# A change to a kernel

A Trainium2 kernel in raw Bass. Each change is traced through the code before it is run; then its result is given, and at the end why.

## The inputs

From the reference program:

~~~python
D_MODEL = 1024
BATCH = 1
SEQ = 1024
DEPTH = 2
N_A_LAYERS = DEPTH // 2
N_B_LAYERS = DEPTH - N_A_LAYERS
CHUNK = 128
SGU_WIDTH = D_MODEL
SGU_GROUPS = 8
SGU_GROUP_DIM = SGU_WIDTH // SGU_GROUPS
HEAD_DIM = 64
N_Q_HEADS = D_MODEL // HEAD_DIM
N_KV_HEADS = 4
Q_PER_KV = N_Q_HEADS // N_KV_HEADS
WINDOW = 128
BLOCK = WINDOW
D_FF = ((8 * D_MODEL // 3 + 255) // 256) * 256
CONV_WIDTH = 3
EPS = 1e-6
kernel_name = "yoco_gmlp_swa_sink_convffn"
_drawn_inputs = setup_inputs
def setup_inputs(seed: int = 0) -> dict:
    key = jax.random.key(seed)
    ks = jax.random.split(key, 20)
    def nrm(k, shape, scale):
        return jax.random.normal(k, shape, jnp.float32) * scale
    def gain(k, shape):
        return 1.0 + 0.1 * jax.random.normal(k, shape, jnp.float32)
    qd = N_Q_HEADS * HEAD_DIM
    return {
        "x": nrm(ks[0], (BATCH, SEQ, D_MODEL), 1.0),
        "a_norm": gain(ks[1], (N_A_LAYERS, D_MODEL)),
        "a_w_in": nrm(ks[2], (N_A_LAYERS, D_MODEL, 2 * SGU_WIDTH), D_MODEL ** -0.5),
        "a_v_norm": gain(ks[3], (N_A_LAYERS, SGU_WIDTH)),
        "a_w_s": nrm(ks[4], (N_A_LAYERS, SGU_GROUPS, CHUNK, CHUNK), CHUNK ** -0.5),
        "a_b_s": gain(ks[5], (N_A_LAYERS, SGU_GROUPS, CHUNK)),
        "a_w_out": nrm(ks[6], (N_A_LAYERS, SGU_WIDTH, D_MODEL), SGU_WIDTH ** -0.5),
        "f_norm": gain(ks[7], (DEPTH, D_MODEL)),
        "f_w_in": nrm(ks[8], (DEPTH, D_MODEL, 2 * D_FF), D_MODEL ** -0.5),
        "f_conv_w": nrm(ks[9], (DEPTH, CONV_WIDTH, 2 * D_FF), CONV_WIDTH ** -0.5),
        "f_conv_b": nrm(ks[10], (DEPTH, 2 * D_FF), 0.02),
        "f_w_out": nrm(ks[11], (DEPTH, D_FF, D_MODEL), D_FF ** -0.5),
        "kv_norm": gain(ks[12], (D_MODEL,)),
        "w_kv": nrm(ks[13], (D_MODEL, 2 * N_KV_HEADS * HEAD_DIM), D_MODEL ** -0.5),
        "k_norm": gain(ks[14], (HEAD_DIM,)),
        "b_norm": gain(ks[15], (N_B_LAYERS, D_MODEL)),
        "b_w_q": nrm(ks[16], (N_B_LAYERS, D_MODEL, qd), D_MODEL ** -0.5),
        "b_q_norm": gain(ks[17], (N_B_LAYERS, HEAD_DIM)),
        "b_sinks": nrm(ks[18], (N_B_LAYERS, N_Q_HEADS), 1.0),
        "b_w_o": nrm(ks[19], (N_B_LAYERS, qd, D_MODEL), qd ** -0.5),
    }
def setup_inputs(seed=0):
    import zlib
    import numpy as np
    out = dict(_drawn_inputs(seed))
    spreads = {}
    factors = {'f_conv_b': 3.245, 'k_norm': 3.597, 'b_norm': 3.514, 'b_q_norm': 3.514, 'b_sinks': 8.0}
    for name, (base, spread) in spreads.items():
        noise = np.random.default_rng([zlib.crc32(name.encode()), seed]).standard_normal(out[name].shape)
        drawn = base * np.exp(spread * noise) if base else spread * noise
        out[name] = __import__('jax').numpy.asarray(drawn.astype(out[name].dtype))
    for name, factor in factors.items():
        out[name] = (out[name] * factor).astype(out[name].dtype)
    return out
~~~

## The kernel

This version passes the check below. Parts that the changes do not touch are left out, as marked.

~~~python
from contextlib import ExitStack
import concourse.bass as bass
from concourse import mybir
P = 128
D = 1024
T = 1024
KT = D // P
NCH = T // P
HALF = T // 2
HD = 64
NKV = 4
QPK = 4
# ... lines 13 to 44 left out
def step_outs(n):
    o = (2 * n + 4) % (2 * KT)
    return [(o // KT, o % KT), (o // KT, o % KT + 1)]
class Count:
    def __init__(self, start=0):
        self.start, self.n, self.i, self.stride, self.first = start, 0, None, 0, 0
# ... lines 51 to 53 left out
    def now(self, off=0):
        v = self.start + self.n + off
        return v if self.i is None else self.i * self.stride + v
    def some(self):
        return self.i is not None or self.start + self.n > 0
    def enter(self, i, stride, first=0):
        self.start, self.n = self.start + self.n - first * stride, 0
        self.i, self.stride, self.first = i, stride, first
    def leave(self, trips):
        assert self.n == self.stride, (self.n, self.stride)
        self.start += self.stride * (trips + self.first)
        self.n, self.i = 0, None
def build(nc, x_t, w_av, w_au, w_ao, w_f_in, w_f_out, w_kv, w_q, w_o, w_s, b_s, params, out_t):
    ctx = ExitStack()
    with ctx:
# ... lines 69 to 79 left out
        small = sb("small", [P, 8, 32], F32)
# ... lines 81 to 87 left out
        v_sb = sb("v_sb", [P, NCH, D], F32, region)
        wst = sb("wst", [P, 8, 2, P], F32R, region)
        bs_bc = sb("bs_bc", [P, 8, P], F32, region)
        vn_hi = sb("vn_hi", [P, NCH, P], F32R, region)
        vn_lo = sb("vn_lo", [P, NCH, P], F32R, region)
# ... lines 93 to 103 left out
        q_sb = sb("q_sb", [P, NKV, NCH, QPK * HD], F32, region)
        k_sb = sb("k_sb", [P, NCH, NKV * HD], F32, region)
        vv_sb = sb("vv_sb", [P, NCH, NKV * HD], F32, region)
# ... lines 107 to 111 left out
        kdup = sb("kdup", [P, NCH, 2, HD], F32, part)
        kT_hi = sb("kT_hi", [P, T], F32R, part)
        kT_lo = sb("kT_lo", [P, T], F32R, part)
        vd_hi = sb("vd_hi", [P, NCH, 2, HD], F32R, part)
        vd_lo = sb("vd_lo", [P, NCH, 2, HD], F32R, part)
# ... lines 117 to 194 left out
        qT_done = sem("qT_done")
        lg_full = sem("lg_full")
        lg_done = sem("lg_done")
# ... lines 198 to 201 left out
        pT_full = sem("pT_full")
# ... lines 203 to 212 left out
        def _(sp):
# ... lines 214 to 229 left out
            def looped(first, trips, body, strides):
                with sp.Fori(first, first + trips) as i:
                    for c, st in zip(use, strides):
                        c.enter(i, st, first)
# ... lines 234 to 276 left out
        def _(pool):
# ... lines 278 to 329 left out
            blk = Count()
            def probabilities(n):
                b0 = 1 if n == 0 else 0
                pool.wait_ge(den_done, blk.add())
                p = lg[:, n % 2, :, b0:2, :].rearrange("p h b s -> p h (b s)")
                nc.gpsimd.tensor_tensor(p, p, small[:, 4 + n % 2, 16:20].unsqueeze(2)
                                        .broadcast_to([P, QPK, P * (2 - b0)]), ALU.mult).then_inc(p_done, 1)
            with pool.Fori(0, NKV) as j:
                blk.enter(j, NCH)
                for n in range(NCH):
                    probabilities(n)
                blk.leave(NKV)
            h_odd(h_hi_f, h_lo_f)
        @block.scalar
        def _(act):
# ... lines 345 to 357 left out
            def root(norm, half):
                c = slice(4 * half, 4 * half + 4)
                act.wait_ge(rec_done, 2 * norm + half + 1)
                nc.scalar.activation(small[:, 2, c], small[:, 3, c], ACT.Sqrt).then_inc(root_done, 1)
# ... lines 362 to 383 left out
            def loop(first, trips, counts, body):
                with act.Fori(first, first + trips) as i:
                    for c, st in counts:
                        c.enter(i, st, first)
# ... lines 388 to 413 left out
            nc.scalar.activation(small[:, 2, 0:NCH], small[:, 3, 0:NCH], ACT.Sqrt).then_inc(vr_root, 1)
# ... lines 415 to 517 left out
                                    (silus, 2), (hi_n, 2), (out_blocks, 4)], body)
                act.wait_ge(out_full[3], out_blocks.now())
                split(s1)
                up_tap(0, PAIRS - 1)
                split(s2)
                product_upper(0)
                up_tap(1, PAIRS - 1)
                product_upper(1)
                out_blocks.add(4)
            ffn(0)
            def f_ready(half, k):
                act.wait_ge(out_free[k % 4], OUTS_F // 4 - 4 + 2 * half + k // 4 + 1)
            def kv_late():
                act.wait_ge(out_full[3], OUTS_F // 4)
                split_scaled(1)
            norm_halves(2, h_hi_b, f_ready, lambda: split_scaled(0), kv_late)
            heads = Count()
            def head_squares(s):
                if heads.some():
                    act.wait_ge(hms_done, heads.now())
                nc.scalar.activation(nrm[:, 0:2, :].rearrange("p a n -> p (a n)"), flat(4 * s, 4),
                                     ACT.Square).then_inc(hsq_done, 1)
            def head_root():
                act.wait_ge(hms_done, heads.add())
                nc.scalar.activation(small[:, 2, :], small[:, 3, :], ACT.Sqrt).then_inc(hroot, 1)
            split_pair(0, split_scaled)
            head_squares(0)
            head_root()
            split_pair(1, split_scaled)
            nc.scalar.activation(vv_sb[:, :, :].rearrange("p n c -> p (n c)"), flat(4, 4),
                                 ACT.Copy).then_inc(cols_free[1], 1)
            def q_body(i):
                for s in range(2):
                    split_pair(s, split_scaled)
                    head_squares(s)
                    head_root()
            loop(0, 2, [(use[0], 2), (use[1], 2), (cols[0], 1), (cols[1], 1), (heads, 2), (halves, 2)], q_body)
            blk = Count()
            grp = Count()
            o_outs = Count(OUTS_F // 4)
            act.wait_ge(cols_free[0], 1 + COLS_ALL)
            act.wait_ge(cols_free[1], 1 + COLS_ALL)
            act.wait_ge(gain_ready, 1)
            def q_upper(j, n):
                nc.scalar.activation(q2[:, :, 0, :],
                                     q_sb[:, bass.ds(j, 1), n, :].rearrange("p a (h d) -> p (a h) d", d=HD),
                                     ACT.Copy).then_inc(q2_hi_done, 1)
            def q_copy(off):
                act.wait_ge(qT_full, blk.now(off))
                nc.scalar.activation(qT[:, :, :].rearrange("p h t -> p (h t)"), flat(6, 1),
                                     ACT.Copy).then_inc(qT_done, 1)
            def p_upper(m):
                st = slice(1 if m == 0 else 0, 2)
                act.wait_ge(pT_full, blk.now(-1))
                nc.scalar.activation(pT_hi[:, st, :], banks[:, 2 + st.start:4, :],
                                     ACT.Copy).then_inc(pT_hi_done, 1)
            def o_upper(m):
                act.wait_ge(o_full, blk.now(-1))
                o_ps = banks[:, 7, :].rearrange("p (m e t) -> p m e t", m=2, e=2)
                for e in range(2):
                    last = nc.scalar.activation(o_hi[e * HD:(e + 1) * HD, :, m * P:(m + 1) * P],
                                                o_ps[e * HD:(e + 1) * HD, :, e, :], ACT.Copy)
                last.then_inc(o_hi_done, 1)
            def v_upper(j, part):
                t = slice(4 * part, 4 * part + 4)
                nc.scalar.activation(vd_hi[:, t, :, :], twice(vv_sb[:, t, bass.ds(j * HD, HD)]),
                                     ACT.Copy).then_inc(vd_hi_done, 1)
            def core(j, first):
                nc.scalar.activation(kdup[:, :, :, :], twice(k_sb[:, :, bass.ds(j * HD, HD)]),
                                     ACT.Copy).then_inc(kdup_done, 1)
                q_upper(j, 0)
                if not first:
                    p_upper(6)
                act.wait_ge(kT_full, grp.add())
                nc.scalar.activation(kT_hi[:, :], flat(0, 2), ACT.Copy,
                                     scale=small[:, 5, 0:1]).then_inc(kT_hi_done, 1)
                q_copy(1)
                v_upper(j, 0)
                q_upper(j, 1)
                if not first:
# ... lines 598 to 616 stand in the diff
                    if not first:
                        if n < 6:
                            o_outs.add()
                        if n == 4:
                            act.wait_ge(out_full[1], o_outs.now(-1))
                            split(0)
                        if n == 6:
                            act.wait_ge(out_full[1], o_outs.now())
                            split(1)
                    if n >= 6:
                        o_outs.add()
                    blk.add()
            core(0, True)
            loop(1, NKV - 1, [(use[0], 1), (use[1], 1), (blk, NCH), (grp, 1), (o_outs, NCH)],
                 lambda j: core(j, False))
            p_upper(6)
            o_upper(6)
            blk.add()
            p_upper(7)
            o_upper(7)
            def b_ready(half, k):
                act.wait_ge(out_free[k % 2], BANKS_B[0] - KT + 4 * half + k // 2 + 1)
            def f_late():
                act.wait_ge(out_full[1], BANKS_B[1] - 2)
                split(0)
            norm_halves(3, h_hi_f, b_ready, lambda: split(2), f_late)
            ffn(1)
        @block.vector
        def _(dve):
            use = [Count() for _ in range(RING)]
            steps = Count()
            def link(ins):
                ins.then_inc(dve_step, 1)
                dve.wait_ge(dve_step, steps.add())
            def split(slot):
                dve.wait_ge(w_hi_done[slot], use[slot].add())
                nc.vector.tensor_tensor(w_lo[:, slot, :], w_raw[:, slot, :], w_hi[:, slot, :].bitcast(F32),
                                        ALU.subtract).then_inc(w_ready[slot], 1)
            def refine(r, root, mean, tmp):
                link(nc.vector.tensor_tensor(tmp, root, root, ALU.mult))
                link(nc.vector.scalar_tensor_tensor(out=tmp, in0=tmp, scalar=-0.5, in1=mean,
                                                    op0=ALU.mult, op1=ALU.mult))
                link(nc.vector.scalar_tensor_tensor(out=r, in0=tmp, scalar=1.5, in1=root,
                                                    op0=ALU.add, op1=ALU.mult))
            def add_square(norm, half, k):
                j = 7 * half + k - 1
                dve.wait_ge(sq_done, 16 * norm + 8 * half + k + 1)
                if j:
                    dve.wait_ge(sq_added, ADDED[norm] + j)
                nc.vector.tensor_tensor(acc[:, half, :], acc[:, half, :], sqs[:, j % 2, :],
                                        ALU.add).then_inc(sq_added, 1)
            def mean_square(norm, half):
                c = slice(4 * half, 4 * half + 4)
                dve.wait_ge(ms_full, 2 * norm + half + 1)
                link(nc.vector.tensor_scalar(small[:, 1, c], banks[:, R_BANK[half], 0:4], 1.0 / D, EPS,
                                             ALU.mult, ALU.add))
                nc.vector.reciprocal(small[:, 3, c], small[:, 1, c]).then_inc(rec_done, 1)
            def diagonals(norm, half):
                c = slice(4 * half, 4 * half + 4)
                dve.wait_ge(root_done, 2 * norm + half + 1)
                refine(small[:, 2, c], small[:, 2, c], small[:, 1, c], small[:, 3, c])
                nc.vector.tensor_tensor(acc[:, half, :].rearrange("p (b t) -> p b t", t=P),
                                        ident[:, :].unsqueeze(1).broadcast_to([P, 4, P]),
                                        small[:, 2, c].unsqueeze(2).broadcast_to([P, 4, P]),
                                        ALU.mult).then_inc(diag_done, 1)
            def h_scaled(norm, half, k, gain):
                if k == 0:
                    dve.wait_ge(r_full, 2 * norm + half + 1)
                t = 8 * half + k
                if t >= 2:
                    dve.wait_ge(h_ready[k % 2], 8 * norm + t // 2)
                x, r = xT[:, k, half * HALF:(half + 1) * HALF], banks[:, R_BANK[half], :]
                if gain is None:
                    nc.vector.tensor_tensor(h_f[:, k % 2, :], r, x, ALU.mult).then_inc(h_f32, 1)
                else:
                    nc.vector.scalar_tensor_tensor(out=h_f[:, k % 2, :], in0=x,
                                                   scalar=par[:, gain + k:gain + k + 1], in1=r,
                                                   op0=ALU.mult, op1=ALU.mult).then_inc(h_f32, 1)
            def h_lower(norm, half, k, h_hi, h_lo):
# ... lines 696 to 730 left out
            def loop(first, trips, counts, body):
                with dve.Fori(first, first + trips) as i:
                    for c, st in counts:
                        c.enter(i, st, first)
# ... lines 735 to 756 left out
            def v_body(i):
                for s in range(2):
# ... lines 759 to 764 left out
                    link(nc.vector.tensor_reduce(small[:, 0, bass.ds(cb * NCH, NCH)], v_sq, AX_X, ALU.add))
            loop(0, 2, [(use[0], 2), (use[1], 2), (cols[0], 1), (cols[1], 1), (steps, 4)], v_body)
            link(nc.vector.tensor_reduce(small[:, 1, 0:NCH], small[:, 0, :].rearrange("p (c n) -> p n c", n=NCH),
                                         AX_X, ALU.add))
            link(nc.vector.tensor_scalar(small[:, 1, 0:NCH], small[:, 1, 0:NCH], 1.0 / D, EPS, ALU.mult, ALU.add))
            nc.vector.reciprocal(small[:, 3, 0:NCH], small[:, 1, 0:NCH]).then_inc(vr_rec, 1)
            dve.wait_ge(vr_root, 1)
            refine(small[:, 2, 0:NCH], small[:, 2, 0:NCH], small[:, 1, 0:NCH], small[:, 3, 0:NCH])
            g_n = Count()
            dve.wait_ge(bs_landed, 16)
            def normalised(g, n):
                vf = nrm[:, 0, :].rearrange("p (n c) -> p n c", c=P)
                nc.vector.tensor_tensor(vf, v_sb[:, :, bass.ds(g * P, P)],
                                        small[:, 2, 0:NCH].unsqueeze(2).broadcast_to([P, NCH, P]),
# ... lines 779 to 782 left out
            def mixed(g, s):
# ... lines 784 to 790 left out
                link(nc.vector.tensor_tensor(m, m, bs_bc[:, bass.ds(g, 1), :].broadcast_to([P, NCH, P]), ALU.add))
# ... lines 792 to 870 left out
                    product(0, i - 1)
                    split(s2)
                    product_lower(0)
                    product(1, i - 1)
                    split(s0)
                    product_lower(1)
                    gate_taps(0, i)
                    split(s1)
                    gate_taps(1, i)
                    split(s2)
                    add_pair_outs(0)
                    split(s0)
                    add_pair_outs(1)
                loop(1, PAIRS - 1, [(use[0], 2), (use[1], 2), (use[2], 2), (tap_n[0], 2), (tap_n[1], 2),
                                    (hi_n, 2), (lo_n, 2), (steps, 4)] + [(c, 4) for c in outs], body)
                split(s1)
                product(0, PAIRS - 1)
                split(s2)
                product_lower(0)
                product(1, PAIRS - 1)
                product_lower(1)
            ffn(0)
            norm_halves(2, h_hi_b, h_lo_b, None, lambda dt: add_out(dt % 4, dt, 0),
                        lambda dt: add_out(dt % 4, dt, 1), lambda: split(0), lambda: split(1))
            heads = Count()
            def head_norm(s, dst):
                n = heads.add()
                dve.wait_ge(hsq_done, n)
                link(nc.vector.tensor_reduce(small[:, 1, :],
                                             nrm[:, 0:2, :].rearrange("p a (h d) -> p (a h) d", d=HD),
                                             AX_X, ALU.add))
                link(nc.vector.tensor_scalar(small[:, 1, :], small[:, 1, :], 1.0 / HD, EPS, ALU.mult, ALU.add))
                nc.vector.reciprocal(small[:, 3, :], small[:, 1, :]).then_inc(hms_done, 1)
                dve.wait_ge(hroot, n)
                refine(small[:, 2, :], small[:, 2, :], small[:, 1, :], small[:, 3, :])
                nc.vector.tensor_tensor(dst, flat(4 * s, 4).rearrange("p (h d) -> p h d", d=HD),
                                        small[:, 2, :].unsqueeze(2).broadcast_to([P, NCH * QPK, HD]),
                                        ALU.mult).then_inc(cols_free[s], 1)
            split(0)
            split(1)
            head_norm(0, k_sb[:, :, :].rearrange("p n (h d) -> p (n h) d", d=HD))
            split(0)
            split(1)
            def q_body(i):
                for s in range(2):
                    split(0)
                    split(1)
                    head_norm(s, q_sb[:, bass.ds(i * 2 + s, 1), :, :]
                              .rearrange("p a n (h d) -> p (a n h) d", d=HD))
            loop(0, 2, [(use[0], 2), (use[1], 2), (heads, 2), (steps, 10)], q_body)
            nc.vector.scalar_tensor_tensor(out=small[:, 5, 0:1], in0=par[:, COL_QG:COL_QG + 1],
                                           scalar=float(HD) ** -0.5, in1=par[:, COL_KG:COL_KG + 1],
                                           op0=ALU.mult, op1=ALU.mult).then_inc(gain_ready, 1)
            dve.wait_ge(gain_ready, 1)
            dve.wait_ge(consts_done, 7)
            blk, grp = Count(), Count()
            sinks = small[:, 5, 4:8]
            top, negm, sink_arg = small[:, 4, 0:4], small[:, 6, 0:4], small[:, 6, 4:8]
            sums, sink_exp = small[:, 7, 0:4], small[:, 7, 4:8]
            def q_lower(j, n, off):
                dve.wait_ge(q2_hi_done, blk.now(off))
                nc.vector.tensor_tensor(q2[:, :, 1, :],
                                        q_sb[:, bass.ds(j, 1), n, :].rearrange("p a (h d) -> p (a h) d", d=HD),
                                        q2[:, :, 0, :].bitcast(F32), ALU.subtract).then_inc(q2_ready, 1)
            def p_lower(m):
                st = slice(1 if m == 0 else 0, 2)
                dve.wait_ge(pT_hi_done, blk.now(-1))
                nc.vector.tensor_tensor(pT_lo[:, st, :], banks[:, 2 + st.start:4, :],
                                        pT_hi[:, st, :].bitcast(F32), ALU.subtract).then_inc(pT_ready, 1)
            def o_lower(m):
                dve.wait_ge(o_hi_done, blk.now(-1))
                o_ps = banks[:, 7, :].rearrange("p (m e t) -> p m e t", m=2, e=2)
                for e in range(2):
                    part = slice(e * HD, (e + 1) * HD)
                    last = nc.vector.tensor_tensor(o_lo[part, :, m * P:(m + 1) * P], o_ps[part, :, e, :],
                                                   o_hi[part, :, m * P:(m + 1) * P].bitcast(F32), ALU.subtract)
                last.then_inc(o_ready, 1)
            def v_lower(j, part, n):
                t = slice(4 * part, 4 * part + 4)
                dve.wait_ge(vd_hi_done, n)
                nc.vector.tensor_tensor(vd_lo[:, t, :, :], twice(vv_sb[:, t, bass.ds(j * HD, HD)]),
                                        vd_hi[:, t, :, :].bitcast(F32), ALU.subtract).then_inc(vd_ready, 1)
            def add_step_outs(n):
                for half, dt in step_outs(n):
                    add_out(dt % 2, dt, half)
            vds = Count()
            def core(j, first):
                q_lower(j, 0, 1)
                if not first:
                    p_lower(6)
                nc.vector.tensor_copy(sinks, par[:, bass.ds(j * QPK + COL_SINK, QPK)])
                for h in range(QPK):
                    last = nc.vector.tensor_scalar(bias_j[:, h, :, :], dist[:, :, :],
                                                   slopes[:, bass.ds(j * QPK + h, 1)], None, ALU.mult)
                last.then_inc(bias_done, 1)
                dve.wait_ge(kT_hi_done, grp.add())
                nc.vector.scalar_tensor_tensor(out=kT_lo[:, :], in0=flat(0, 2), scalar=small[:, 5, 0:1],
                                               in1=kT_hi[:, :].bitcast(F32), op0=ALU.mult,
                                               op1=ALU.subtract).then_inc(kT_ready, 1)
                if not first:
                    add_step_outs(0)
                v_lower(j, 0, vds.add())
# ... lines 973 to 983 stand in the diff
                    for h in range(QPK):
                        last = nc.vector.tensor_tensor_reduce(
                            lg[:, n % 2, h, b0:2, :].rearrange("p b s -> p (b s)"),
                            banks[:, h // 2, h % 2 * 256:h % 2 * 256 + P * (2 - b0)],
                            bias_j[:, h, b0:2, :].rearrange("p b s -> p (b s)"),
                            1.0, sinks[:, h:h + 1], ALU.add, ALU.max, top[:, h:h + 1])
                    last.then_inc(lg_done, 1)
# ... lines 991 to 1004 stand in the diff
                    if not first:
                        if n == 4:
                            split(0)
                        if n == 6:
                            split(1)
                    blk.add()
            core(0, True)
            loop(1, NKV - 1, [(use[0], 1), (use[1], 1), (blk, NCH), (grp, 1), (steps, 2 * NCH), (vds, 2),
                              (outs[0], NCH), (outs[1], NCH)], lambda j: core(j, False))
            p_lower(6)
            add_step_outs(0)
            o_lower(6)
            blk.add()
            p_lower(7)
            add_step_outs(1)
            o_lower(7)
            norm_halves(3, h_hi_f, h_lo_f, COL_F_NORM + KT, nothing,
                        lambda dt: add_out(dt % 2, dt, 1), lambda: split(2), lambda: split(0))
            ffn(1)
            for half in range(2):
                for dt in range(KT):
                    add_out(dt % 4, dt, half)
        @block.tensor
        def _(pe):
            use = [Count() for _ in range(RING)]
            def loop(first, trips, counts, body):
                with pe.Fori(first, first + trips) as i:
                    for c, st in counts:
                        c.enter(i, st, first)
                    body(i)
                    for c, st in counts:
                        c.leave(trips)
            def mean(norm, half, added):
                pe.wait_ge(sq_added, added)
                for t in range(4):
                    mm = nc.tensor.matmul(banks[:, R_BANK[half], t:t + 1], acc[:, half, t * P:(t + 1) * P],
                                          ones[:, 0:1], start=True, stop=True)
                mm.then_inc(ms_full, 1)
            def spread(norm, half):
                pe.wait_ge(diag_done, 2 * norm + half + 1)
                nc.tensor.matmul(banks[:, R_BANK[half], :], ones[:, :], acc[:, half, :], start=True,
                                 stop=True).then_inc(r_full, 1)
            def h_wait(norm, half, k):
                pe.wait_ge(h_ready[k % 2], 8 * norm + 4 * half + k // 2 + 1)
            def three(out, w_h, w_l, m_h, m_l, start, stop, **kw):
                nc.tensor.matmul(out, w_h, m_h, start=start, stop=False, **kw)
                nc.tensor.matmul(out, w_h, m_l, start=False, stop=False, **kw)
                return nc.tensor.matmul(out, w_l, m_h, start=False, stop=stop, **kw)
            cols = [Count(1), Count(1)]
            def columns(s, h_hi, h_lo, norm=None, then=None):
                pe.wait_ge(cols_free[s], cols[s].now())
                for half in range(2):
                    for kh in range(2):
                        if half == 0:
                            pe.wait_ge(w_ready[kh], use[kh].add())
                        for n in range(4 * half, 4 * half + 4):
                            bank, c0 = 4 * s + n // 2, n % 2 * 256
                            for k4 in range(4):
                                k = 4 * kh + k4
                                if norm is not None and n % 4 == 0:
                                    h_wait(norm, half, k)
                                mm = three(banks[:, bank, c0:c0 + 256],
                                           h_hi[:, k, n * P:(n + 1) * P], h_lo[:, k, n * P:(n + 1) * P],
                                           w_hi[:, kh, k4 * 256:(k4 + 1) * 256], w_lo[:, kh, k4 * 256:(k4 + 1) * 256],
                                           k == 0 and n % 2 == 0, k == KT - 1, skip_group_check=True)
                        if half:
                            mm.then_inc(cols_full[s] if kh else cols_half, 1)
                        if then and (half, kh) == (0, 0):
                            then()
                cols[s].add()
            tiles = [Count(), Count()]
            def rows(slot, s, h_hi, h_lo):
                pe.wait_ge(w_ready[slot], use[slot].add())
                if tiles[s].some():
                    pe.wait_ge(tile_free[s], tiles[s].now())
                for half in range(2):
                    tok = slice(half * HALF, (half + 1) * HALF)
                    for k in range(KT):
                        mm = three(banks[:, 2 * s + half, :], w_hi[:, slot, k * P:(k + 1) * P],
# ... lines 1084 to 1132 left out
            def mix(g):
# ... lines 1134 to 1137 left out
                for n in range(NCH):
# ... lines 1139 to 1149 left out
                mix(i * 2 + 2)
                rows(1, 1, h_hi_a, h_lo_a)
            loop(0, 3, [(use[0], 1), (use[1], 1), (tiles[0], 1), (tiles[1], 1), (g_n, 2)], u_body)
            mix(7)
            pe.wait_ge(mix_free, KT)
            def o_tile(s, y_wait):
                pe.wait_ge(w_ready[s], use[s].add())
                for b in (2 * s, 2 * s + 1):
                    if outs[b].some():
                        pe.wait_ge(out_free[b], outs[b].now())
                for k in range(KT):
                    if y_wait:
                        pe.wait_ge(y_ready, k + 1)
                    for half in range(2):
                        tok = slice(half * HALF, (half + 1) * HALF)
                        mm = three(banks[:, 4 + 2 * s + half, :], w_hi[:, s, k * P:(k + 1) * P],
                                   w_lo[:, s, k * P:(k + 1) * P], h_hi_a[:, k, tok], h_lo_a[:, k, tok],
                                   k == 0, k == KT - 1)
                        if k == KT - 1:
                            mm.then_inc(out_full[2 * s + half], 1)
                outs[2 * s].add()
                outs[2 * s + 1].add()
            o_tile(0, True)
            o_tile(1, False)
            def o_body(i):
                o_tile(0, False)
                o_tile(1, False)
            loop(1, 3, [(use[0], 1), (use[1], 1)] + [(c, 1) for c in outs], o_body)
            pairs = Count()
            s0, s1, s2 = FFN_SLOTS
            def ffn(norm, then):
                first_rows(norm, (s0, s1), h_hi_f, h_lo_f, then)
                rows(s2, 0, h_hi_f, h_lo_f)
                rows(s0, 1, h_hi_f, h_lo_f)
                def body(i):
                    rows(s1, 0, h_hi_f, h_lo_f)
                    rows(s2, 1, h_hi_f, h_lo_f)
                    pe.wait_ge(c_ready, pairs.add(2))
                    pair_outs(s0, c_hi_f, c_lo_f)
                    pair_outs(s1, c_hi_f, c_lo_f)
                    rows(s2, 0, h_hi_f, h_lo_f)
                    rows(s0, 1, h_hi_f, h_lo_f)
                loop(1, PAIRS - 1, [(use[0], 2), (use[1], 2), (use[2], 2), (tiles[0], 2), (tiles[1], 2),
                                    (pairs, 2)] + [(c, 4) for c in outs], body)
                pe.wait_ge(c_ready, pairs.add(2))
                pe.wait_ge(w_ready[s1], use[s1].add())
                pe.wait_ge(w_ready[s2], use[s2].add())
            def tail_out(half, dt):
                pair_out(dt % 4, (s1, s2)[dt // 4], dt % 4, half, c_hi_f, c_lo_f)
            def norm_beside(norm, out, at):
                for dt in range(KT):
                    out(1, dt)
                    if dt == at:
                        mean(norm, 0, ADDED[norm] + 7)
                    if dt == at + 2:
                        spread(norm, 0)
                mean(norm, 1, ADDED[norm] + 14)
            for half in range(2):
                mean(1, half, ADDED[1] + 16)
            for half in range(2):
                spread(1, half)
            ffn(1, lambda: None)
            for dt in range(KT):
                tail_out(0, dt)
            norm_beside(2, tail_out, 1)
            columns(0, h_hi_b, h_lo_b, 2, lambda: spread(2, 1))
            columns(1, h_hi_b, h_lo_b)
            def q_body(i):
                columns(0, h_hi_b, h_lo_b)
                columns(1, h_hi_b, h_lo_b)
            loop(0, 2, [(use[0], 2), (use[1], 2), (cols[0], 1), (cols[1], 1)], q_body)
            pe.wait_ge(cols_free[0], cols[0].now())
            pe.wait_ge(cols_free[1], cols[1].now())
            pe.wait_ge(consts_done, 2)
            blk, grp = Count(), Count()
            def q_transpose(off):
                pe.wait_ge(q2_ready, blk.now(off))
                for h in range(QPK):
                    mm = nc.tensor.transpose(banks[:, 6, h * P:(h + 1) * P],
# ... lines 1229 to 1238 stand in the diff
                    nc.tensor.matmul(to, qT[:, h, :], kT_hi[:, k0:k0 + 256], start=True, stop=False)
                    mm = nc.tensor.matmul(to, qT[:, h, :], kT_lo[:, k0:k0 + 256], start=False, stop=True)
                mm.then_inc(lg_full, 1)
            def weighted(m, wait_o):
                pe.wait_ge(pT_ready, blk.now(-1))
                if wait_o:
                    pe.wait_ge(o_ready, blk.now(-2))
                if m in (0, 4):
                    pe.wait_ge(vd_ready, grp.now() * 2 - (1 if m == 0 else 0))
                keys = (1,) if m == 0 else (0, 1)
                for b in keys:
                    v = m - 1 + b
                    mm = three(banks[:, 7, :], vd_hi[:, v, :, :].rearrange("p a d -> p (a d)"),
                               vd_lo[:, v, :, :].rearrange("p a d -> p (a d)"),
                               pT_hi[:, b, :], pT_lo[:, b, :], b == keys[0], b == 1)
                mm.then_inc(o_full, 1)
            def p_transpose(m):
                pe.wait_ge(p_done, blk.now())
                for b in ((1,) if m == 0 else (0, 1)):
                    for h in range(QPK):
                        mm = nc.tensor.transpose(banks[:, 2 + b, h * P:(h + 1) * P],
                                                 lg[:, m % 2, h, b, :], ident[:, :])
                mm.then_inc(pT_full, 1)
            def attn_out(half, dt):
                pair_out(dt % 2, dt // 4, dt % 4, half, o_hi, o_lo)
            def step_out(n, which):
                half, dt = step_outs(n)[which]
                if which == 0:
                    if n == 0 or n == 6:
                        slot = 1 if n == 0 else 0
                        pe.wait_ge(w_ready[slot], use[slot].add())
                    if n == 6:
                        pe.wait_ge(o_ready, blk.now(-2))
                    if n == 2:
                        pe.wait_ge(o_ready, blk.now(-2))
                attn_out(half, dt)
            def core(j, first):
                if not first:
                    step_out(0, 0)
                    pe.wait_ge(lg_done, blk.now())
                pe.wait_ge(kdup_done, grp.add())
                for n in range(NCH):
                    mm = nc.tensor.transpose(banks[:, n // 4, n % 4 * P:(n % 4 + 1) * P],
                                             kdup[:, n, :, :].rearrange("p a d -> p (a d)"), ident[:, :])
# ... lines 1283 to 1301 stand in the diff
                        p_transpose(n - 1)
                    blk.add()
            core(0, True)
            loop(1, NKV - 1, [(use[0], 1), (use[1], 1), (blk, NCH), (grp, 1), (outs[0], NCH), (outs[1], NCH)],
                 lambda j: core(j, False))
            step_out(0, 0)
            weighted(6, True)
            p_transpose(7)
            step_out(0, 1)
            blk.add()
            step_out(1, 0)
            step_out(1, 1)
            weighted(7, True)
            blk.add()
            pe.wait_ge(o_ready, blk.now(-2))
            norm_beside(3, attn_out, 3)
            ffn(3, lambda: spread(3, 1))
            for half in range(2):
                for dt in range(KT):
                    tail_out(half, dt)
def kernel(**inputs):
    import numpy as np
    import concourse.bacc as bacc
    from concourse.bass_utils import run_bass_kernel_spmd
    a = {k: np.asarray(v) for k, v in inputs.items()}
    def by_features(w):
        return w.reshape(KT, P, -1, P).transpose(2, 1, 0, 3).reshape(-1, P, HB)
    def by_columns(w):
        return w.reshape(2, 4, P, -1, 256).transpose(3, 0, 2, 1, 4).reshape(-1, P, HB)
    def by_inputs(w):
        return w.reshape(-1, 2, P, 2, 512).transpose(0, 3, 2, 1, 4).reshape(-1, P, HB)
    def per_tile(g):
        return g.reshape(-1, P).T
    conv = [per_tile(c) for layer in range(2) for c in (*a["f_conv_w"][layer], a["f_conv_b"][layer])]
    params = np.concatenate(
        [per_tile(a["a_norm"]), per_tile(a["f_norm"]), per_tile(a["kv_norm"]), per_tile(a["b_norm"]),
         per_tile(a["a_v_norm"]), np.tile(a["b_q_norm"].reshape(HD, 1), (2, 1)),
         np.tile(a["k_norm"].reshape(HD, 1), (2, 1)), np.tile(a["b_sinks"].reshape(1, -1), (P, 1)), *conv], 1)
    w_in = a["a_w_in"][0]
    arrays = {
        "x_t": a["x"][0].T,
        "w_av": by_columns(w_in[:, D:]),
        "w_au": by_features(w_in[:, :D]),
        "w_ao": by_features(a["a_w_out"][0]),
        "w_f_in": np.concatenate([by_features(w) for w in a["f_w_in"]]),
        "w_f_out": np.concatenate([by_inputs(w) for w in a["f_w_out"]]),
        "w_kv": by_columns(a["w_kv"]),
        "w_q": by_columns(a["b_w_q"][0]),
        "w_o": by_inputs(a["b_w_o"][0]),
        "w_s": a["a_w_s"][0].transpose(2, 0, 1).reshape(P, -1),
        "b_s": a["a_b_s"][0].reshape(-1),
        "params": params,
    }
    nc = bacc.Bacc("TRN2", target_bir_lowering=False, num_devices=1)
    feeds, args = {}, []
    for name, array in arrays.items():
        feeds[f"in_{name}"] = np.ascontiguousarray(array)
        args.append(nc.dram_tensor(f"in_{name}", array.shape, F32, kind="ExternalInput").ap())
    args.append(nc.dram_tensor("out_t", (D, T), F32, kind="ExternalOutput").ap())
    build(nc, *args)
    result = run_bass_kernel_spmd(nc, [feeds], core_ids=[0])
    return np.ascontiguousarray(result.results[0]["out_t"].T).reshape(1, T, D)
~~~

## The check

Each version is built for the chip and then run in the instruction-level simulator with its race detector on. The run must end, and the outputs must be finite and agree with the reference within bounds. A version can fail by a data race, a semaphore race, a deadlock, NaN or inf, wrong values, a read of memory that it has not written, or a refusal by the build. The simulator fills memory that was never written with NaN and refuses most reads of bytes that still belong to an earlier tile.

## Change 1, to the kernel above

~~~diff
--- before.py
+++ after.py
@@ -598,19 +598,19 @@
                     o_upper(6)
                 for n in range(NCH):
                     old = n >= 2 or (n == 1 and not first)
-                    if n and old:
+                    if old:
                         p_upper((n - 2) % NCH)
+                    if n + 1 < NCH:
+                        q_copy(2)
+                    if n + 2 < NCH:
+                        q_upper(j, n + 2)
                     act.wait_ge(negm_done, blk.now(1))
                     b0 = 1 if n == 0 else 0
                     for h in range(QPK):
                         nc.scalar.activation(lg[:, n % 2, h, b0:2, :], lg[:, n % 2, h, b0:2, :], ACT.Exp,
                                              bias=small[:, 6, h:h + 1], accum_out=small[:, 7, h:h + 1])
                     nc.scalar.activation(small[:, 7, 4:8], small[:, 6, 4:8], ACT.Exp).then_inc(exp_done, 1)
-                    if n + 1 < NCH:
-                        q_copy(2)
-                    if n + 2 < NCH:
-                        q_upper(j, n + 2)
-                    if n and old:
+                    if old:
                         o_upper((n - 2) % NCH)
                     if n == 1:
                         v_upper(j, 1)
@@ -973,11 +973,16 @@
                 if not first:
                     o_lower(6)
                 dve.wait_ge(bias_done, grp.now())
+                q_lower(j, 1, 2)
                 for n in range(NCH):
                     old = n >= 2 or (n == 1 and not first)
                     b0 = 1 if n == 0 else 0
                     dve.wait_ge(lg_full, blk.now(1))
-                    if n + 1 < NCH:
+                    if n >= 2 or not first:
+                        dve.wait_ge(pT_full, blk.now(-1))
+                    if n == 0:
+                        nc.vector.memset(small[:, 4, 28:29], 0.0)
+                    elif n + 1 < NCH:
                         q_lower(j, n + 1, 2)
                     else:
                         p_lower(n - 2)
@@ -991,14 +996,14 @@
                     dve.wait_ge(lg_done, blk.now(1))
                     link(nc.vector.tensor_scalar(negm, top, -1.0, None, ALU.mult))
                     nc.vector.tensor_tensor(sink_arg, negm, sinks, ALU.add).then_inc(negm_done, 1)
-                    if n and old and n + 1 < NCH:
+                    if old and n + 1 < NCH:
                         p_lower((n - 2) % NCH)
                     if (n and not first) or n >= 6:
                         add_step_outs(n)
                     dve.wait_ge(exp_done, blk.now(1))
                     link(nc.vector.tensor_tensor(small[:, 4, 8:12], sums, sink_exp, ALU.add))
                     nc.vector.reciprocal(small[:, 4 + n % 2, 16:20], small[:, 4, 8:12]).then_inc(den_done, 1)
-                    if n and old:
+                    if old:
                         o_lower((n - 2) % NCH)
                     if n == 1:
                         v_lower(j, 1, vds.add())
@@ -1229,10 +1234,10 @@
                                              q2[:, h, :, :].rearrange("p a d -> p (a d)").bitcast(F32),
                                              ident[:, :])
                 mm.then_inc(qT_full, 1)
-            def logits(n):
-                pe.wait_ge(qT_done, blk.now(1))
+            def logits(n, off):
+                pe.wait_ge(qT_done, blk.now(off))
                 if n:
-                    pe.wait_ge(lg_done, blk.now())
+                    pe.wait_ge(lg_done, blk.now(off - 1))
                 k0 = max(n - 1, 0) * P
                 for h in range(QPK):
                     to = banks[:, h // 2, h % 2 * 256:(h % 2 + 1) * 256]
@@ -1283,19 +1288,19 @@
                 mm.then_inc(kT_full, 1)
                 q_transpose(1)
                 if not first:
-                    step_out(0, 1)
                     weighted(6, True)
                     p_transpose(7)
                 pe.wait_ge(kT_ready, grp.now())
+                logits(0, 1)
                 for n in range(NCH):
-                    logits(n)
-                    has_outs = (n and not first) or n >= 6
-                    if has_outs:
-                        step_out(n, 0)
                     if n + 1 < NCH:
                         q_transpose(2)
-                    if has_outs:
+                    if (n and not first) or n >= 6:
+                        step_out(n, 0)
+                    if not first or n >= 6:
                         step_out(n, 1)
+                    if n + 1 < NCH:
+                        logits(n + 1, 2)
                     if n >= 2 or (n == 1 and not first):
                         weighted((n - 2) % NCH, not first or n > 2)
                     if n:
~~~

### Trace

1. Hunks in order.
- ACT `core` loop: `q_copy(2)` and `q_upper(j, n + 2)` move above `act.wait_ge(negm_done, blk.now(1))`; `n and old` becomes `old`. Touches `qT`, `q2`, bank 6, `qT_full`, `qT_done`, `q2_hi_done`.
- DVE `core`: new `q_lower(j, 1, 2)` before the loop; new wait on `pT_full`; a memset of `small[:, 4, 28:29]` at n = 0; in-loop `q_lower` only for n = 1..6.
- DVE, later lines: `n and old` becomes `old`.
- PE `logits(n, off)`: waits on `qT_done` and `lg_done` take an offset.
- PE `core`: `step_out(0, 1)` leaves the place before the `kT_ready` wait and enters block 0; `logits(0, 1)` precedes the loop; block n now runs `q_transpose(2)`, step outs, `logits(n + 1, 2)`, `weighted`, `p_transpose(n - 1)`.

2. Conditions. `old = n >= 2 or (n == 1 and not first)` is false at n = 0, so dropping `n and` changes nothing. No behaviour follows from those edits.

3. The `logits` counts, with g = `blk.now()` at block n. `logits(0, 1)` waits `qT_done` g+1, the copy of block 0. In block n, `logits(n + 1, 2)` waits `qT_done` g+2, the copy for n+1, and `lg_done` g+1, the reads of banks 0 and 1 for block n. At n = 7 it is skipped. Thus 8 calls per group, and each write to banks 0 and 1 follows the DVE reads of the preceding block. The counts are right.

4. Can `qT` be overwritten while `logits(n)` still reads it? `q_copy(2)` waits `qT_full` g+2, incremented by the last transpose of `q_transpose(2)`, issued on PE after `logits(n)`. The Trainium skill's TensorE page says that matmuls start and complete in program order, so those reads are over. Bank 6 is rewritten only after `logits(n)` waited `qT_done`, so the preceding copy out of it is complete. Both close.

5. Can `q2` be overwritten early? `q_upper(j, n + 2)` follows `q_copy(2)`, which waited for the transposes of n+1 to finish reading `q2`. The new `q_lower(j, 1, 2)` waits `q2_hi_done` g+2, from `q_upper(j, 1)`, which ACT issues after `q_copy(1)`; block 0's transposes are then complete. In-loop, n = 1 lowers q 2, n = 6 lowers q 7; with the two pre-loop calls that is 8 increments of `q2_ready`. At n = 7 the `else` arm still gives `p_lower(5)`. Counts and data agree.

6. Is `lg[:, n % 2]` rewritten before `p_transpose(n - 2)` has read it? `logits(n)` now precedes that transpose on PE, so `lg_full` no longer covers it. The added line `dve.wait_ge(pT_full, blk.now(-1))` waits for g−1 transposes, exactly block g−2. At j = 0, n = 2: value 1, block 0's. At j = 1, n = 0: value 7, previous block 6, same slot 0. At j = 1, n = 1: value 8, previous block 7. For j = 0, n = 0 and 1 the slots are fresh. The wait closes it.

7. The memset writes one F32 column per partition at row 4, column 28, of the `[P, 8, 32]` tile. Printed attention uses of row 4 are columns 0:4, 8:12 and 16:20, disjoint from it. Its engine, dtype and memory are ordinary for VectorE.

8. Group j = 0 by hand for progress. PE reaches `logits(0, 1)` after `kT_ready`; DVE, with `first` true, skips `add_step_outs(0)` and `o_lower(6)`, runs `v_lower(0, 0)` and then `q_lower(0, 1, 2)`, so `q2_ready` reaches 2. PE's `q_transpose(2)` at n = 0 waits for 2 and passes. ACT copies `qT`, and `logits(1)` follows once `lg_done` is 1. At n = 3, PE has `q_transpose(2)` waiting for `q2_ready` 5, supplied by DVE's `q_lower(0, 4, 2)` after `lg_full` 4 and `pT_full` 2; both come from PE's block 2. ACT's early `q_copy(2)` needs only that transpose. At n = 6, step outs follow the q transposes, and DVE adds them after its in-loop `q_lower`. The group progresses.

9. Group j = 1, where the moved `step_out(0, 1)` first matters; g = 8. PE queue: `step_out(0, 0)`, kT transposes, `q_transpose(1)`, `weighted(6, True)`, `p_transpose(7)`, wait `kT_ready` 2, `logits(0, 1)`, then block 0: `q_transpose(2)`, and only after it `step_out(0, 1)`.
The question is who feeds `q_transpose(2)`. Its line `pe.wait_ge(q2_ready, blk.now(off))` waits for 10. By then `q2_ready` holds 8 from group 0 plus 1 from `q_lower(1, 0, 1)`, so 9. The tenth is the new `q_lower(j, 1, 2)`.

10. DVE queue at j = 1: `q_lower(j, 0, 1)`, `p_lower(6)`, sinks, bias, `kT_lo` with `kT_ready`, then `if not first: add_step_outs(0)`, then `v_lower(j, 0, ...)`, `o_lower(6)`, the `bias_done` wait, and only then `q_lower(j, 1, 2)`.
`step_outs(0)` gives o = 4, so `(0, 4)` and `(0, 5)`: `add_out(0, 4, 0)` and `add_out(1, 5, 0)`. The second adds the tile that `step_out(0, 1)` produces through `attn_out(0, 5)`.
The body of `add_out` is left out. The printed call consumes the PSUM result of that very step, so it has to wait for the completion of that matmul group; ACT's printed lines use `out_full[1]` for the same purpose.

11. Is there another route? DVE stands in `add_out(1, 5, 0)` until PE completes `step_out(0, 1)`. PE stands at `q2_ready` 10, ahead of that step in its queue. The only `q2_ready` increment is in DVE's `q_lower`, behind the blocked add. The TensorE page allows weight loads to be pulled ahead, while MATMULs keep program order, so PE cannot reach the step past the waiting transpose. ACT can finish `q_upper(1, 1)`, giving `q2_hi_done` 10, but then waits in block 0 at `q_copy(2)` for `qT_full` 10. None of them can move.
In the earlier order, `step_out(0, 1)` stood before the `kT_ready` wait, so it preceded the second q transpose and the add was satisfied.

12. Remaining places. `step_out(n, 1)` for n ≥ 1 has its q transpose fed by DVE in the same block before `add_step_outs(n)`, so the cycle is confined to n = 0 of groups 1 to 3. The tail keeps `step_out(0, 1)` after `p_transpose(7)` with no q transpose between. Banks 2 and 3 are still guarded: `weighted(n - 2)` waits `pT_ready` before `p_transpose(n - 1)` writes them.

13. Weighing: no race appeared in group 0, and the cycle PE `q2_ready` → DVE `q_lower` → DVE `add_out` → PE `step_out(0, 1)` holds on every schedule at j = 1. The one unseen line is the wait inside `add_out`, which the dataflow requires. The forecast is a deadlock at the start of the second key group.

Verdict before the run: it deadlocks (chance of passing: 3 in 100).

### Result

The version deadlocked.

~~~text
DeadlockException: Deadlock detected!
simulate(): machine quiescent with 28 timeline(s) still parked — deadlock:
  core 0 I-1350: parked on SemWait { wait: SyncWait { sync_type: semaphore, id: 180, ant_name: Some("qT_full"), wait_mode: sem_ge_reg, wait_value: None, wait_reg: Some("Activation_tmp_1347") }, receive_overhead_ns: 8 }
  core 0 I-2966: parked on SemWait { wait: SyncWait { sync_type: semaphore, id: 144, ant_name: Some("out_full1"), wait_mode: sem_ge_reg, wait_value: None, wait_reg: Some("DVE_tmp_2961") }, receive_overhead_ns: 7 }
  core 0 I-522: parked on SemWait { wait: SyncWait { sync_type: semaphore, id: 186, ant_name: Some("den_done"), wait_mode: sem_ge_reg, wait_value: None, wait_reg: Some("Pool_tmp_519") }, receive_overhead_ns: 35 }
  core 0 I-6491: parked on SemWait { wait: SyncWait { sync_type: semaphore, id: 179, ant_name: Some("q2_ready"), wait_mode: sem_ge_reg, wait_value: None, wait_reg: Some("PE_tmp_6488") }, receive_overhead_ns: 29 }
[cut]
~~~

## Trying a fix

Steps 9 to 11 found it: `q2_ready` at I-6491 is PE, `out_full1` at I-2966 is DVE, `qT_full` at I-1350 is ACT; `den_done` is Pool, starved. The listing is cut. Moving `q_lower(j, 1, 2)` above `add_step_outs(0)` supplies count 10 and keeps PE's new order.

~~~diff
--- before.py
+++ after.py
@@ -968,4 +968,5 @@
                                                in1=kT_hi[:, :].bitcast(F32), op0=ALU.mult,
                                                op1=ALU.subtract).then_inc(kT_ready, 1)
+                q_lower(j, 1, 2)
                 if not first:
                     add_step_outs(0)
@@ -974,5 +975,4 @@
                     o_lower(6)
                 dve.wait_ge(bias_done, grp.now())
-                q_lower(j, 1, 2)
                 for n in range(NCH):
                     old = n >= 2 or (n == 1 and not first)
~~~

The moved `q_lower` waits only for ACT's `q_upper(j, 1)`, behind `q_copy(1)` and PE's `q_transpose(1)`; none needs the pending adds. `q_transpose(2)` and then `step_out(0, 1)` can run, and `q2_ready` still rises eight times per group. That ACT chain also orders the overwrite of `q2` after its last reads. The remaining risk is a hazard in groups 1 to 3, which the deadlock kept from running, or in the left-out `add_out`. Chance of passing: 87 in 100.

The patched version passed the check.

The run confirms that the deadlock is gone and that groups 1 to 3 complete without a race or wrong values in the simulator; the patched version was not run on a chip. The patch cures the fault: no wait is dropped and PE's new order stays. It adds an ordering: `add_step_outs(0)` and `v_lower(j, 0, ...)` now stand behind ACT's `q_upper(j, 1)`. `o_lower(6)` already did, since it waits for ACT's `o_upper(6)`, which follows that call. The printed tail needs no mend.

## Why change 1 failed

The rule is that two in-order queues must not each hold, behind a wait, what the other's wait needs. It comes from PE's and DVE's program order, read from the code. Before the change, `step_out(0, 1)` came before the `kT_ready` wait and any wait for the second lowered q, so `add_step_outs(0)` was satisfied where it stands.

A chip would hang too (not run): the Trainium skill's page on debugging hangs names an unsatisfiable set of semaphore waits as a cause.

The trace in hindsight. The forecast was right. Steps 9 to 11 decided it.

Step 10 rested on the left-out body of `add_out`; the message settles that doubt, since DVE is parked on the completion of an output matmul. It also confirms step 11's ACT wait. The failing run did not test the race checks of steps 4 to 6 for later groups. The patched version completed all four groups with the race detector on, which bears those checks out in the simulator, with `q_lower(j, 1, 2)` at its new place.

To carry over. When a producer step is moved later on one engine's queue, list the waits it now stands behind, and check that no engine supplying them first waits for that step's result. Trace the first trip on which the conditional step runs, here `not first`.
